# A change to a kernel

A Trainium2 kernel in raw Bass. Each change is traced through the code before it is run; then its result is given, and at the end why.

## The inputs

From the reference program:

~~~python
D_MODEL = 1024
BATCH = 1
SEQ = 1024
DEPTH = 1
DEC_BATCH = 1
DEC_SEQ = 256
PAST_LEN = 128
F32 = jnp.float32
HEAD_DIM = 64
MIX_WIDTH = D_MODEL
N_HEADS_A = MIX_WIDTH // (2 * HEAD_DIM)
WIDTH_A = N_HEADS_A * HEAD_DIM
N_HEADS_B = MIX_WIDTH // (2 * HEAD_DIM)
N_KV_B = N_HEADS_B // 4
WIDTH_B = N_HEADS_B * HEAD_DIM
KV_WIDTH_B = N_KV_B * HEAD_DIM
IN_COLS = 3 * WIDTH_A + WIDTH_B + 2 * KV_WIDTH_B
SPLITS = (WIDTH_A, 2 * WIDTH_A, 3 * WIDTH_A, 3 * WIDTH_A + WIDTH_B, 3 * WIDTH_A + WIDTH_B + KV_WIDTH_B)
DILATED_PATTERNS = ((128, 1), (512, 4), (2048, 16))
ROPE_THETA = 500000.0
ROPE_DIMS_A = HEAD_DIM // 4
AXIAL_THETA = 10000.0
GRID_W = 64
Q_BLOCK = 128
N_GROUPS = 4
EXPERTS_PER_GROUP = 8
N_EXPERTS = N_GROUPS * EXPERTS_PER_GROUP
TOP_K_IN_GROUP = 2
D_EXPERT = D_MODEL // 2
MOE_BLOCK = 128
EPS = 1e-6
NEG = -1e30
kernel_name = 'hybrid_dilated_axial_hmoe_encoder'
_drawn_inputs = setup_inputs
def setup_inputs(seed: int = 0) -> dict:
    key = jax.random.key(seed)
    ks = jax.random.split(key, 26)
    D = D_MODEL
    nrm = jax.random.normal
    return {
        'x_prompt': nrm(ks[0], (BATCH, SEQ, D), F32),
        'x_sample': nrm(ks[1], (DEC_BATCH, DEC_SEQ, D), F32),
        'c_prompt': nrm(ks[2], (BATCH, D), F32),
        'c_sample': nrm(ks[3], (DEC_BATCH, D), F32),
        'ln1_g': 1.0 + 0.05 * nrm(ks[4], (DEPTH, D), F32),
        'ln2_g': 1.0 + 0.05 * nrm(ks[5], (DEPTH, D), F32),
        'w_ada': 0.5 * D ** -0.5 * nrm(ks[6], (DEPTH, D, 6 * D), F32),
        'b_ada': 0.02 * nrm(ks[7], (DEPTH, 6 * D), F32),
        'w_in': D ** -0.5 * nrm(ks[8], (DEPTH, D, IN_COLS), F32),
        'w_out': MIX_WIDTH ** -0.5 * nrm(ks[9], (DEPTH, MIX_WIDTH, D), F32),
        'qn_g': 1.0 + 0.05 * nrm(ks[10], (DEPTH, HEAD_DIM), F32),
        'kn_g': 1.0 + 0.05 * nrm(ks[11], (DEPTH, HEAD_DIM), F32),
        'on_a_g': 1.0 + 0.05 * nrm(ks[12], (DEPTH, WIDTH_A), F32),
        'on_b_g': 1.0 + 0.05 * nrm(ks[13], (DEPTH, WIDTH_B), F32),
        'w_rg': D ** -0.5 * nrm(ks[14], (DEPTH, D, N_GROUPS), F32),
        'b_rg': 0.01 * nrm(ks[15], (DEPTH, N_GROUPS), F32),
        'w_re': D ** -0.5 * nrm(ks[16], (DEPTH, D, N_EXPERTS), F32),
        'b_re': 0.01 * nrm(ks[17], (DEPTH, N_EXPERTS), F32),
        'w1': D ** -0.5 * nrm(ks[18], (DEPTH, N_EXPERTS, D, D_EXPERT), F32),
        'w3': D ** -0.5 * nrm(ks[19], (DEPTH, N_EXPERTS, D, D_EXPERT), F32),
        'w2': D_EXPERT ** -0.5 * nrm(ks[20], (DEPTH, N_EXPERTS, D_EXPERT, D), F32),
        'lnf_g': 1.0 + 0.05 * nrm(ks[21], (D,), F32),
        'w_adaf': 0.5 * D ** -0.5 * nrm(ks[22], (D, 2 * D), F32),
        'b_adaf': 0.02 * nrm(ks[23], (2 * D,), F32),
    }
def setup_inputs(seed=0):
    import zlib
    import numpy as np
    out = dict(_drawn_inputs(seed))
    spreads = {}
    factors = {'ln1_g': 4.974,
     'ln2_g': 3.299,
     'qn_g': 8.0,
     'kn_g': 8.0,
     'on_a_g': 4.43,
     'on_b_g': 4.625,
     'b_rg': 37.895,
     'b_re': 8.0}
    for name, (base, spread) in spreads.items():
        noise = np.random.default_rng([zlib.crc32(name.encode()), seed]).standard_normal(out[name].shape)
        drawn = base * np.exp(spread * noise) if base else spread * noise
        out[name] = jnp.asarray(drawn.astype(out[name].dtype))
    for name, factor in factors.items():
        out[name] = (out[name] * factor).astype(out[name].dtype)
    return out
~~~

## The kernel

This version passes the check below. Parts that the changes do not touch are left out, as marked.

~~~python
from contextlib import ExitStack
import numpy as np
import concourse.bass as bass
from concourse import mybir
F32 = mybir.dt.float32
F32R = mybir.dt.float32r
BF16 = mybir.dt.bfloat16
I32 = mybir.dt.int32
ALU = mybir.AluOpType
ACT = mybir.ActivationFunctionType
AX = mybir.AxisListType
P = 128
D = 1024
KC = D // P
S0, S1 = 1024, 256
T = S0 + S1
NT = T // P
NT0 = S0 // P
HD = 64
NHA = NHB = 8
NKVB = 2
NKH = NHA + NKVB
WA = NHA * HD
IN_COLS = 3 * WA + WA + 2 * NKVB * HD
EPS = 1e-6
NG, EPG, NE, FE = 4, 8, 32, 512
HALF = 512
SCALE = HD ** -0.5
VW = HD + 1
BW = HD + 2
VA = NHA * VW
WIN = 256
NOV = (2 * T) // P - 1
NBLK = NE + NOV
NRAW, NEXTRA = 12, 8
BLOCKS = [(0, 512), (512, 1024), (1024, 1536), (1536, 2048), (2048, 2304)]
class Steps:
    def __init__(self, eng, sem):
        self.eng, self.sem, self.base, self.n = eng, sem, 0, 0
# ... lines 40 to 50 left out
class Memory:
# ... lines 52 to 58 left out
    def sb(self, name, shape, dt=F32):
        return self.ctx.enter_context(self.nc.sbuf_tensor(f"{self.prefix}_{name}", shape, dt))
    def ps(self, name, shape=(P, 512), dt=F32):
        return self.ctx.enter_context(self.nc.psum_tensor(f"{self.prefix}_{name}", list(shape), dt))
    def sem(self, name):
        self.owned.append(self.nc.alloc_semaphore(f"{self.prefix}_{name}"))
        return self.owned[-1]
# ... lines 66 to 72 left out
def stage_modulation(nc, w_hi, w_lo, cT, first, x_all, c_all, w_ada, b_ada, ln1_g, w_in, rope_tab, qn_g, kn_g, mods):
    NR = 10
    WHALF = IN_COLS // 2
    NV, NC, NWC = 2, 2 * KC, 2 * KC
    with ExitStack() as ctx:
# ... lines 78 to 80 left out
        ident = m.sb("ident", [2, 2])
# ... lines 82 to 131 left out
        def _(dve):
# ... lines 133 to 144 left out
            for n in range(NWC):
                k, half = divmod(n, 2)
                cols = slice(half * WHALF, (half + 1) * WHALF)
# ... lines 148 to 179 left out
def stage_projection(nc, w_hi, w_lo, cT, first, x_all, mods, rope_tab, w_ada, b_ada, w_adaf, b_adaf, ln2_g, lnf_g, q_dram, k_dram, v_dram):
    CW, KS, NR = 256, 4, 2
    with ExitStack() as ctx:
# ... lines 183 to 190 left out
        ident = m.sb("ident", [P, P])
# ... lines 192 to 205 left out
        PLACE = (slice(0, 512), slice(512, 1024), None, slice(1024, 1536), slice(1536, 1792))
        vectors = [(w_ada, b_ada, v * D, {4: ln2_g}.get(v)) for v in range(2, 6)] + [(w_adaf, b_adaf, 0, None), (w_adaf, b_adaf, D, lnf_g)]
        PARTS = [(v, part) for v in range(len(vectors)) for part in range(D // CW)]
# ... lines 209 to 213 left out
        PLACES = [(t, n) for t in range(NT) for n in ((3, 4, 0, 1, 2) if t == LAST else (0, 1, 2, 3, 4))]
        PLACE_OF = {place: g for g, place in enumerate(PLACES)}
# ... lines 216 to 227 left out
        def _(sp):
# ... lines 229 to 232 left out
            def load_ring(i):
                part, c = divmod(i, KC // KS)
# ... lines 235 to 240 left out
            def load_bias(i):
                v, part = PARTS[i]
                _, b, c0, norm = vectors[v]
                cols = slice(c0 + part * CW, c0 + (part + 1) * CW)
# ... lines 245 to 251 left out
            def store_row(i):
                v, part = PARTS[i]
# ... lines 254 to 262 left out
            def body(t, b, u, s_next, last):
# ... lines 264 to 270 left out
                for n in order(last):
# ... lines 272 to 284 left out
                    dst, c, w = stores[n]
# ... lines 286 to 289 left out
                    rows = values[:].rearrange("p h d -> p (h d)") if n == 2 else stage[:, PLACE[n]]
# ... lines 291 to 321 left out
        def _(act):
# ... lines 323 to 333 left out
            def body(t, b, u, s_next, last):
                if not last:
                    square(t + 1, 1 - b, u + b)
                for n in order(last):
                    lo, hi = BLOCKS[n]
# ... lines 339 to 435 left out
        def _(pe):
# ... lines 437 to 443 left out
            def modulate(i):
                if i >= NSLOT:
                    return
                part, c = divmod(i, KC // KS)
                pe.wait_ge(ring_loaded[i % NR], 16 * (i // NR + 1))
                if part >= 2 and c == 0:
                    pe.wait_ge(group_added, KS * (part - 1))
# ... lines 451 to 458 left out
            def body(t, b, u, s_next, last):
                pe.wait_ge(hT_ready, t + 1)
                for n in order(last):
                    lo, hi = BLOCKS[n]
                    if PLACE_OF[t, n] >= 4:
                        t0, n0 = PLACES[PLACE_OF[t, n] - 4]
                        pe.wait_ge(bank_read[n0], t0 + 2)
# ... lines 466 to 477 left out
class Ahead:
    def __init__(self, m):
        self.raw, self.ident = m.sb("raw", [P, NRAW, D]), m.sb("ident", [P, P])
        self.gain = m.sb("gain", [P, KC])
        self.raw_loaded, self.w_loaded = m.sems("raw_loaded", NRAW), m.sems("w_loaded", KC)
        self.o_loaded, self.x_loaded, self.gain_loaded = m.sems("o_loaded", 2), m.sems("x_loaded", 2), m.sem("gain_loaded")
    def load_weights(self, sp, w_out, on_a_g, on_b_g, x_all):
        half = P // 2
        sp.dma_start(self.gain[0:half, :], on_a_g.rearrange("(p k) -> p k", k=KC)).then_inc(self.gain_loaded, 16)
        sp.dma_start(self.gain[half:P, :], on_b_g.rearrange("(p k) -> p k", k=KC)).then_inc(self.gain_loaded, 16)
        for k in range(KC):
            sp.dma_start(self.raw[:, k, :], w_out.rearrange("(p k) n -> p k n", k=KC)[:, k, :]).then_inc(self.w_loaded[k], 16)
        for t in range(2):
            sp.dma_start(self.raw[:, KC + 2 + t, :], x_all[t * P:(t + 1) * P, :]).then_inc(self.x_loaded[t], 16)
    def load_o(self, sp, o_dram):
        for t in range(2):
            sp.dma_start(self.raw[:, KC + t, :], o_dram[t * P:(t + 1) * P, :]).then_inc(self.o_loaded[t], 16)
def stage_dilated(nc, ahead, kT_b, kL_b, v2_b, parts_b, qT_b, ident_f, ident, fold, q_dram, k_dram, v_dram, count_tab, branches, y_dram):
    near_dram, far_dram = branches
    HP, STEPS = NHA // 2, NT0 + 1
    LAST = NHA * STEPS
    PAD = 64
    KW = PAD + S0 + PAD + S1
    SAMPLE = PAD + S0 + PAD
# ... lines 502 to 514 stand in the diff
        sc = [m.ps(f"sc{i}") for i in range(2)]
# ... lines 516 to 525 stand in the diff
        block = ctx.enter_context(nc.Block())
        def turns(i):
# ... lines 528 to 533 stand in the diff
            return range(i, i + 1) if i < 7 else range(2 * i - 7, 2 * i - 5)
# ... lines 535 to 543 stand in the diff
            sp.wait_ge(pads_made, 5)
            sp.dma_start(v_near[64:P, 0].rearrange("p h d -> p (h d)"), va[0:64, :]).then_inc(v_loaded, 16)
            sp.dma_start(v_near[:, 1:NT0].rearrange("p t h d -> p t (h d)"), va[64:S0 - 64, :].rearrange("(t p) n -> p t n", p=P)
                         ).then_inc(v_loaded, 16)
            sp.dma_start(v_near[0:64, NT0].rearrange("p h d -> p (h d)"), va[S0 - 64:S0, :]).then_inc(v_loaded, 16)
            for g in range(2):
                sp.dma_start(v_far[:, 4 * g:4 * g + 4].rearrange("p c h d -> p c (h d)"),
# ... lines 551 to 570 stand in the diff
                    sp.dma_start(far_dram[g * 512:(g + 1) * 512, h, :].rearrange("(p c) d -> p c d", c=4),
                                 ob[:, b, 4 * g:4 * g + 4, 1, :]).then_inc(stored[b], 16)
                sp.dma_start(near_dram[0:S0, h, :].rearrange("(t p) d -> p t d", p=P), ob[:, b, 0:NT0, 0, :]).then_inc(stored[b], 16)
# ... lines 574 to 580 stand in the diff
            pool.memset(v_near[:, 0], 0.0).then_inc(pads_made, 1)
# ... lines 582 to 588 stand in the diff
                pool.wait_ge(q_hi, h + 1)
                pool.tensor_tensor(parts_q[:, h % 2, :, 1, :], q[:, :, cols], parts_q[:, h % 2, :, 0, :].bitcast(F32), ALU.subtract
                                   ).then_inc(q_lo, 1)
            for kv in range(NKVB):
                pool.wait_ge(b_hi, 2 * kv + 1)
                pool.tensor_tensor(parts_k[:, kv, :, 2, :], k[:, :, kv * HD:(kv + 1) * HD], parts_k[:, kv, :, 0, :].bitcast(F32), ALU.subtract
                                   ).then_inc(b_lo, 1)
                if kv == 0:
                    pool.wait_ge(b_hi, 2)
                    pool.tensor_tensor(parts_b[:, :, 1, :].rearrange("p (t a) d -> p t a d", a=2), q[:, 0:4, P:2 * P].rearrange("p t (a d) -> p t a d", d=HD),
                                       parts_b[:, :, 0, :].rearrange("p (t a) d -> p t a d", a=2).bitcast(F32), ALU.subtract).then_inc(b_lo, 1)
            pool.wait_ge(b_hi, 4)
            for kv in range(NKVB):
                step = pool.tensor_tensor(v2_b[:, :, kv, 1, :], q[:, :, kv * HD:(kv + 1) * HD], v2_b[:, :, kv, 0, :].bitcast(F32),
                                          ALU.subtract)
            step.then_inc(b_lo, 1)
# ... lines 605 to 611 stand in the diff
                for c in range(2):
                    step = act.copy(parts_k[:, h % 2, :, c, :], k[:, :, cols])
                step.then_inc(k_hi, 1)
                act.wait_ge(q_loaded[h // 2], 16)
                act.copy(parts_q[:, h % 2, :, 0, :], q[:, :, cols]).then_inc(q_hi, 1)
            def split_hi_b(kv):
                act.wait_ge(kv_loaded, 32)
                act.wait_ge(turned, NGR * (NHA - 1 + kv))
                for c in range(2):
                    step = act.copy(parts_k[:, kv, :, c, :], k[:, :, kv * HD:(kv + 1) * HD])
                step.then_inc(b_hi, 1)
                if kv == 0:
                    act.wait_ge(qb_loaded, 16)
                    act.copy(parts_b[:, :, 0, :].rearrange("p (t a) d -> p t a d", a=2), q[:, 0:4, P:2 * P].rearrange("p t (a d) -> p t a d", d=HD)).then_inc(b_hi, 1)
                    return
                for i in range(NKVB):
                    step = act.copy(v2_b[:, :, i, 0, :], q[:, :, i * HD:(i + 1) * HD])
                step.then_inc(b_hi, 1)
            def keep_turned(h, i):
                n = NGR * h + i
                what, t0, w = turns(i)
                act.wait_ge(turned, n + 1)
                if i == 0 and h >= 2:
                    act.wait_ge(scores_ready, STEPS * (h - 1))
                if what == 2:
# ... lines 637 to 642 stand in the diff
                    act.copy(kL[:, h % 2, c:c + w * P], gp[n % 2][:, 0:w * P]).then_inc(turn_kept, 1)
            def keep_turned_b(i):
                n = NGR * NHA + i
                kv, what, t0 = TURNS_B[i]
                act.wait_ge(turned, n + 1)
                if what == "q":
                    act.copy(qT_b[:].rearrange("p h t -> p (h t)"), gp[n % 2][:]).then_inc(turn_kept, 1)
                    return
                dst = kT_b if what == "k" else kL_b
                if kv is None:
                    act.copy(dst[:, :, S0:T], gp[n % 2][:].rearrange("p (k t) -> p k t", k=NKVB)).then_inc(turn_kept, 1)
                else:
                    act.copy(dst[:, kv, t0 * P:(t0 + 4) * P], gp[n % 2][:]).then_inc(turn_kept, 1)
            def exp(n):
                h, i = divmod(n, STEPS)
                act.wait_ge(masked, n + 1)
                if n >= 2:
                    act.wait_ge(tp_ready, n - 1)
                for x in range(2):
                    step = act.activation(prob[:, n % 2, x, :], s[:, n % 2, x, :], ACT.Exp, bias=ob[:, h % 2, i, x, HD + 1:BW], scale=-1.0)
                step.then_inc(exped, 1)
            act.wait_ge(zeros_made, 1)
            act.activation(warm[:], zeros[:, 0:1], ACT.Exp)
            split_hi(0)
            act.wait_ge(pads_made, 5)
# ... lines 668 to 689 left out
        def _(dve):
            dve.wait_ge(id_made, 2)
            dve.tensor_copy(ident[:], ident_f[:]).then_inc(id_ready, 1)
            dve.tensor_tensor(fold[:], ident_f[:, 0:HD], ident_f[:, HD:P], ALU.add).then_inc(id_ready, 1)
            dve.memset(parts_k[:, :, :, 3, :].bitcast(F32), 0.0).then_inc(pads_made, 1)
            for z in (kT, kL):
                dve.memset(z[:, :, 0:PAD].bitcast(F32), 0.0)
                dve.memset(z[:, :, PAD + S0:SAMPLE].bitcast(F32), 0.0).then_inc(pads_made, 1)
            def mask(n):
                h, i = divmod(n, STEPS)
                if n == 0:
                    dve.wait_ge(counts_loaded, 16)
                if i == 0 and h >= 2:
                    dve.wait_ge(stored[h % 2], 64 * (h // 2))
                dve.wait_ge(scores_ready, n + 1)
                if n >= 2:
                    dve.wait_ge(exped, n - 1)
                for x in range(2):
                    if i == NT0:
                        table = 5 + x
                    elif x == 0:
                        table = 0 if i == 0 else 2 if i == NT0 - 1 else 1
                    else:
                        table = 3 + i // 4
                    step = dve.tensor_tensor_reduce(s[:, n % 2, x, :], sc[n % 2][:, x * WIN:(x + 1) * WIN], counts[:, table, :], -SCALE, 3e38,
                                                    ALU.add, ALU.min, ob[:, h % 2, i, x, HD + 1:BW])
                step.then_inc(masked, 1)
            def keep_pT(n):
                dve.wait_ge(tp_ready, n + 1)
                if n >= 2:
                    dve.wait_ge(pv_ready, n - 1)
                dve.tensor_copy(pT[:, n % 2].rearrange("p c t -> p (c t)"), tp[n % 2][:]).then_inc(pT_kept, 1)
            def keep_o(g):
                h, j = divmod(g, 3)
                dve.wait_ge(pv_ready, 3 * (g + 1))
                dve.tensor_copy(ob[:, h % 2, 3 * j:3 * j + 3, :, 0:VW],
                                op[g % 2][:, 0:6 * VW].rearrange("p (s x d) -> p s x d", x=2, d=VW)).then_inc(o_kept, 1)
            mask(0)
            mask(1)
            for n in range(LAST):
                if n + 2 < LAST:
                    mask(n + 2)
                keep_pT(n)
                if n >= 3 and n % 3 == 1:
                    keep_o(n // 3 - 1)
            keep_o(LAST // 3 - 1)
        @block.tensor
        def _(pe):
# ... lines 738 to 744 stand in the diff
                    if what == 2:
                        src = parts_q[:, h % 2, t0 + t].rearrange("p a d -> p (a d)")
                    elif what == 0:
                        src = parts_k[:, h % 2, t0 + t, 0:2].rearrange("p a d -> p (a d)")
                    else:
                        src = parts_k[:, h % 2, t0 + t, 2:4].rearrange("p a d -> p (a d)")
                    mm = pe.transpose(gp[n % 2][:, t * P:(t + 1) * P].bitcast(F32R), src, ident[:])
                mm.then_inc(turned, 1)
            def turn_b(i):
                n = NGR * NHA + i
                kv, what, t0 = TURNS_B[i]
                pe.wait_ge(b_lo, 2 if what == "q" else 1 if kv == 0 else 3)
                pe.wait_ge(turn_kept, n - 1)
                for j in range(4):
                    of, t = (j // 2, NT0 + j % 2) if kv is None else (kv, t0 + j)
                    if what == "q":
                        src = parts_b[:, j].rearrange("p a d -> p (a d)")
                    elif what == "k":
                        src = parts_k[:, of, t, 0:2].rearrange("p a d -> p (a d)")
                    else:
                        src = parts_k[:, of, t, 2:4].rearrange("p a d -> p (a d)")
                    mm = pe.transpose(gp[n % 2][:, j * P:(j + 1) * P].bitcast(F32R), src, ident[:])
                mm.then_inc(turned, 1)
            def scores(n):
                h, i = divmod(n, STEPS)
                b = h % 2
                if i == 0:
                    pe.wait_ge(turn_kept, NGR * (h + 1))
# ... lines 773 to 788 stand in the diff
                if n >= 2:
                    pe.wait_ge(pT_kept, n - 1)
                for j in range(4):
                    mm = pe.transpose(tp[n % 2][:, j * P:(j + 1) * P], prob[:, n % 2, j // 2, (j % 2) * P:(j % 2 + 1) * P], ident_f[:])
                mm.then_inc(tp_ready, 1)
            def values(n):
                h, i = divmod(n, STEPS)
                g = n // 3
                pe.wait_ge(pT_kept, n + 1)
                if n == 0:
                    pe.wait_ge(v_loaded, 16 * 6)
                if n % 3 == 0 and g >= 2:
                    pe.wait_ge(o_kept, g - 1)
# ... lines 802 to 811 left out
                mm.then_inc(pv_ready, 1)
            pe.wait_ge(id_ready, 2)
            pe.wait_ge(pads_made, 5)
# ... lines 815 to 818 left out
            for n in range(LAST):
# ... lines 820 to 822 left out
                p_transposes(n)
                if h + 1 < NHA:
                    for j in turns_at(i):
                        turn(h + 1, j)
                else:
                    for j in turns_b_at(i):
                        turn_b(j)
# ... lines 830 to 836 stand in the diff
    MAIN = [tile < NT0 for tile in TILES]
    UNITS = [(t, kv) for t in range(NT) for kv in range(NKVB)]
    STEPS = [(u, hh) for u, (t, _) in enumerate(UNITS) for hh in (range(G) if MAIN[t] else (None,))]
    LAST, NU = len(STEPS), len(UNITS)
    FIRST_OF = {u: min(n for n, (w, _) in enumerate(STEPS) if w == u) for u in range(NU)}
    END_OF = {u: max(n for n, (w, _) in enumerate(STEPS) if w == u) + 1 for u in range(NU)}
    def chunks(u):
        return (NT0, 0) if MAIN[UNITS[u][0]] else (2, NT0)
    def before(t):
        return sum(MAIN[:t])
    def branch_loads(t):
        return sum(32 if MAIN[i] else 16 for i in range(t % 2, t + 1, 2))
    with ExitStack() as ctx:
        m = Memory(nc, ctx, "gqa")
        q = m.sb("q", [P, 2, WA])
        parts, qT = (parts0, m.sb("parts", [P, NHB, 2, HD], F32R)), (qT0, m.sb("qT", [P, G, P], F32R))
        s, prob = m.sb("s", [P, 2, S0]), m.sb("prob", [P, 2, S0])
        p_hi, p_lo = m.sb("p_hi", [P, 2, NT0, G, P], F32R), m.sb("p_lo", [P, 2, NT0, G, P], F32R)
        oT = m.sb("oT", [P, 2, G, P])
        neg_max, den, rden = m.sb("neg_max", [P, 2, G]), m.sb("den", [P, 4, G]), m.sb("rden", [P, 2, G])
        o = m.sb("o", [P, 2, 2, WA])
# ... lines 858 to 863 stand in the diff
        tp = [m.ps(f"tp{i}") for i in range(2)]
        ot, gp = m.ps("ot"), m.ps("gp")
        names = ("consts", "mso_ready", "rso_ready", "normed", "q_hi", "q_lo", "used", "qT_kept", "scores_ready", "masked", "exped",
                 "pv_ready", "oT_kept", "rden_ready", "o_ready", "gapped", "weighted", "summed", "rsum_ready", "merged", "lowest")
        (consts, mso_ready, rso_ready, normed, q_hi, q_lo, used, qT_kept, scores_ready, masked, exped, pv_ready, oT_kept, rden_ready,
         o_ready, gapped, weighted, summed, rsum_ready, merged, lowest) = (m.sem(n) for n in names)
        tp_ready, hi_kept, lo_kept = m.sems("tp_ready", 2), m.sems("hi_kept", 2), m.sems("lo_kept", 2)
        q_loaded, stored, joined, parts_loaded = (m.sems("q_loaded", 2), m.sems("stored", 2), m.sems("joined", 2),
# ... lines 872 to 882 left out
        def halves(dst, u, hh, half):
# ... lines 884 to 886 left out
            return (dst[:, u % 2, 0:2, 2 * half:2 * half + 2, :], tp[half][:].rearrange("p (h c t) -> p c h t", h=2, t=P))
        @block.sync
        def _(sp):
            def load_q(t):
                sp.dma_start(q[:, t % 2, :], q_dram[TILES[t] * P:(TILES[t] + 1) * P, WA:2 * WA]).then_inc(q_loaded[t % 2], 16)
            def load_branches(t):
                rows = slice(TILES[t] * P, (TILES[t] + 1) * P)
                sp.dma_start(near[:, t % 2], near_dram[rows]).then_inc(parts_loaded[t % 2], 16)
                if MAIN[t]:
                    sp.dma_start(far[:, t % 2], far_dram[rows]).then_inc(parts_loaded[t % 2], 16)
            load_q(1)
            load_branches(0)
# ... lines 899 to 904 stand in the diff
                        sp.wait_ge(stored[b], 16)
                    ahead.load_o(sp, o_dram)
                if t + 1 < NT:
                    if t >= 1:
                        sp.wait_ge(merged, t)
                    load_branches(t + 1)
                sp.wait_ge(normed, 2 * t + 1)
                sp.dma_start(o_dram[TILES[t] * P:(TILES[t] + 1) * P, 0:WA], o[:, t % 2, 0, :]).then_inc(joined[t % 2], 16)
                if t + 3 < NT:
                    sp.wait_ge(q_lo, t + 1)
                    load_q(t + 3)
                sp.wait_ge(normed, 2 * t + 2)
                sp.dma_start(o_dram[TILES[t] * P:(TILES[t] + 1) * P, WA:2 * WA], o[:, t % 2, 1, :]).then_inc(stored[t % 2], 16)
# ... lines 918 to 927 stand in the diff
                if t >= 2:
                    pool.wait_ge(used, TURN["q", 2 * (t - 2) + 1] + 1)
                pool.tensor_copy(parts[t % 2][:, :, 0, :], v).then_inc(q_hi, 1)
                pool.wait_ge(q_hi, t)
                pool.tensor_tensor(parts[t % 2][:, :, 1, :], v, parts[t % 2][:, :, 0, :].bitcast(F32), ALU.subtract).then_inc(q_lo, 1)
            def join(t):
                b = t % 2
                pool.wait_ge(weighted, before(t) + 1)
                pool.tensor_tensor(near[:, b, :, 0:VW], near[:, b, :, 0:VW], weight[:, 0, :].unsqueeze(2).to_broadcast([P, NHA, VW]), ALU.mult)
                pool.tensor_tensor(far[:, b, :, 0:VW], far[:, b, :, 0:VW], weight[:, 1, :].unsqueeze(2).to_broadcast([P, NHA, VW]), ALU.mult
                                   ).then_inc(summed, 1)
                pool.wait_ge(summed, 2 * before(t) + 1)
                pool.tensor_tensor(near[:, b, :, 0:VW], near[:, b, :, 0:VW], far[:, b, :, 0:VW], ALU.add).then_inc(summed, 1)
            def divide(t):
# ... lines 942 to 945 left out
                pool.tensor_tensor(o[:, b, 0, :].rearrange("p (h d) -> p h d", d=HD), near[:, b, :, 0:HD],
                                   rsum[:].unsqueeze(2).to_broadcast([P, NHA, HD]), ALU.mult).then_inc(merged, 1)
# ... lines 948 to 967 left out
        def _(act):
            def exp(n):
                u, hh = STEPS[n]
                act.wait_ge(masked, n + 1)
                if n >= 2:
                    act.wait_ge(tp_ready[1], n - 1)
                if hh is not None:
                    act.activation(prob[:, n % 2, :], s[:, n % 2, :], ACT.Exp, bias=neg_max[:, u % 2, hh:hh + 1], scale=-1.0,
                                   accum_out=den[:, u % 4, hh:hh + 1]).then_inc(exped, 1)
# ... lines 977 to 1018 left out
        def _(dve):
# ... lines 1020 to 1031 left out
            def keep_lo(n):
                u, hh = STEPS[n]
                for half in range(2):
                    dve.wait_ge(hi_kept[half], n + 1)
                    lo, src = halves(p_lo, u, hh, half)
                    hi, _ = halves(p_hi, u, hh, half)
# ... lines 1038 to 1110 left out
        def _(pe):
# ... lines 1112 to 1138 left out
            def values(u, part, of):
# ... lines 1140 to 1146 left out
                lo, hi = part * n_ch // of, (part + 1) * n_ch // of
# ... lines 1148 to 1191 left out
def stage_output(nc, ahead, w1, w3, logits, o_dram, x_all, mods, w_rg, b_rg, w_re, b_re,
                 x1, h2_dram):
    NL = NG + NE
    with ExitStack() as ctx:
        m = Memory(nc, ctx, "out")
        w_hi, w_lo = m.sb("w_hi", [P, KC, D], F32R), m.sb("w_lo", [P, KC, D], F32R)
        ring, ring_loaded, gain, ident = ahead.raw, ahead.raw_loaded, ahead.gain, ahead.ident
# ... lines 1199 to 1272 left out
        def _(act):
            act.wait_ge(gain_loaded, 32)
            act.sem_inc(h2_stored, 16)
            def weights_hi(i):
                c, k = divmod(i, KC)
                cols = slice(c * HALF, (c + 1) * HALF)
# ... lines 1279 to 1305 left out
        def _(dve):
            dve.sem_inc(logits_kept, 1)
            def weights_lo(i):
                c, k = divmod(i, KC)
                cols = slice(c * HALF, (c + 1) * HALF)
# ... lines 1311 to 1396 left out
def stage_route(nc, extra, extra_loaded, w2, w3, logits, gates, slots, tokens, overflow):
# ... lines 1398 to 1400 left out
    with ExitStack() as ctx:
# ... lines 1402 to 1412 left out
        v1, v2, v3 = (m.sb(n, [P, NT]) for n in ("v1", "v2", "v3"))
# ... lines 1414 to 1419 left out
        before = m.sb("before", [P, NT + 1, NE], BF16)
# ... lines 1421 to 1428 left out
        own_sem, consts, subbed, exped, d_ready, e_ready, sel_ready, pos_ready, places_ready, tokens_ready = (
# ... lines 1430 to 1451 left out
        def _(sp):
            for n in range(NEXTRA):
                w, k = (w2[0], FE // P) if n < NEXTRA // 2 else (w3[1], KC)
                rows = slice(n, n + 1) if n < NEXTRA // 2 else slice(2 * n - NEXTRA, 2 * n - NEXTRA + 2)
# ... lines 1456 to 1565 left out
def stage_experts(nc, raw, raw_loaded, extra, extra_loaded, tokens, h2_dram, w1, w3, w2, y_dram):
    FC = FE // P
    CH, NSPL = D, 6
    with ExitStack() as ctx:
        m = Memory(nc, ctx, "exp")
        w_hi, w_lo = m.sb("w_hi", [P, NSPL, CH], F32R), m.sb("w_lo", [P, NSPL, CH], F32R)
        rows = m.sb("rows", [P, 2], I32)
# ... lines 1573 to 1577 left out
        ident = m.sb("ident", [P, P])
        pa, pb, thp = m.ps("pa"), m.ps("pb"), m.ps("thp")
        py, txp = m.ps("py", (P, D)), m.ps("txp", (P, D))
# ... lines 1581 to 1624 left out
        def _(sp):
            def body(e, b=None, turn=None):
                for c in chunks(e):
# ... lines 1628 to 1630 left out
                    dst, loaded, _ = raw_at(e, c)
# ... lines 1632 to 1811 left out
def stage_overflow(nc, tokens, overflow, h2_dram, w1, w3, w2, y_dram):
    FC = FE // P
    with ExitStack() as ctx:
        m = Memory(nc, ctx, "ovf")
        w1_sb, w3_sb, w2_sb = m.sb("w1", [P, KC, FE]), m.sb("w3", [P, KC, FE]), m.sb("w2", [P, FC, D])
        rows = m.sb("rows", [P, 1], I32)
        xg, xT = m.sb("xg", [P, D]), m.sb("xT", [P, KC, P])
        u, hm, hT, y = m.sb("u", [P, FE]), m.sb("hm", [P, FE]), m.sb("hT", [P, FC, P]), m.sb("y", [P, D])
        ident = m.sb("ident", [P, P])
        pa, pb, thp = m.ps("pa"), m.ps("pb"), m.ps("thp")
        py, txp = m.ps("py", (P, D)), m.ps("txp", (P, D))
# ... lines 1823 to 1905 left out
def stage_combine(nc, raw, gates, slots, x1, y_dram, mods, out):
    NY, NM, AHEAD = 3, 3, 4
    with ExitStack() as ctx:
# ... lines 1909 to 1913 left out
        rows = m.sb("rows", [P, NT, 2], I32)
        ident, gate = m.sb("ident", [P, P]), m.sb("gate", [P, NT, 2, P])
        mix = [m.ps(f"mix{i}", (P, D)) for i in range(NM)]
        names = ("eps_made", "id_made", "rows_ready", "gate_ready", "mixed", "gated", "x2_ready", "ms_ready", "rstd_ready", "scaled", "res_ready")
        (eps_made, id_made, rows_ready, gate_ready, mixed, gated, x2_ready, ms_ready, rstd_ready, scaled, res_ready) = (m.sem(n) for n in names)
# ... lines 1919 to 2016 left out
def hybrid_encoder_kernel(nc, x_all, c_all, ln1_g, ln2_g, w_ada, b_ada, w_in, w_out, qn_g, kn_g, on_a_g, on_b_g,
# ... lines 2018 to 2022 left out
    branches = scratch("near", (T, NHA, BW)), scratch("far", (S0, NHA, BW))
    o, h2 = scratch("o", (T, D)), scratch("h2", (T, D))
    y = scratch("y", (NBLK * P, D))
    with ExitStack() as ctx:
# ... lines 2027 to 2029 left out
        stage_modulation(nc, w_hi, w_lo, cT, first, x_all, c_all, w_ada, b_ada, ln1_g, w_in, rope_tab, qn_g, kn_g, mods)
        stage_projection(nc, w_hi, w_lo, cT, first, x_all, mods, rope_tab, w_ada, b_ada, w_adaf, b_adaf, ln2_g, lnf_g, q, k, v)
    late = ExitStack()
    ahead = Ahead(Memory(nc, late, "ahead"))
    with ExitStack() as ctx:
        m = Memory(nc, ctx, "kv")
        kT, kL, v2 = m.sb("kT", [P, NKVB, T], F32R), m.sb("kL", [P, NKVB, T], F32R), m.sb("v2", [P, NT, NKVB, 2, HD], F32R)
# ... lines 2037 to 2043 stand in the diff
        logits, gates = m.sb("logits", [P, NT, NG + NE]), m.sb("gates", [P, 2, NT])
        slots, tokens = m.sb("slots", [P, 2, NT], I32), m.sb("tokens", [P, NBLK], I32)
        overflow = m.sb("overflow", [1, NOV + 1], I32)
        with ExitStack() as ring_ctx:
            raw, raw_loaded = ahead.raw, ahead.raw_loaded
            stage_output(nc, ahead, w1, w3, logits, o, x_all, mods, w_rg, b_rg, w_re, b_re,
                         x1, h2)
# ... lines 2051 to 2053 left out
            stage_experts(nc, raw, raw_loaded, extra, extra_loaded, tokens, h2, w1, w3, w2, y)
# ... lines 2055 to 2063 left out
    for S in (S0, S1):
# ... lines 2065 to 2103 left out
~~~

## The check

Each version is built for the chip and then run in the instruction-level simulator with its race detector on. The run must end, and the outputs must be finite and agree with the reference within bounds. A version can fail by a data race, a semaphore race, a deadlock, NaN or inf, wrong values, a read of memory that it has not written, or a refusal by the build. The simulator fills memory that was never written with NaN and refuses most reads of bytes that still belong to an earlier tile.

## Change 1, to the kernel above

~~~diff
--- before.py
+++ after.py
@@ -502,13 +502,16 @@
     NGR = STEPS
     with ExitStack() as ctx:
         m = Memory(nc, ctx, "dil")
-        rows = ahead.raw[:].rearrange("p s d -> p (s d)")
-        q, k = (rows[:, i * NT * WA:(i + 1) * NT * WA].rearrange("p (t n) -> p t n", n=WA) for i in range(2))
+        flat = ahead.raw[:].rearrange("p s d -> p (s d)")
+        sizes = (NT * 2 * P, NT * 2 * P, 7 * WIN, WIN, (NT0 + 1) * VA)
+        q, k, counts, zeros, v_near = (flat[:, sum(sizes[:i]):sum(sizes[:i + 1])] for i in range(len(sizes)))
+        q, k = (z.rearrange("p (t n) -> p t n", n=2 * P) for z in (q, k))
+        counts, v_near = counts.rearrange("p (n w) -> p n w", w=WIN), v_near.rearrange("p (t h d) -> p t h d", h=NHA, d=VW)
+        far_k, far_l = m.sb("far_k", [P, 2, 4, WIN], F32R), m.sb("far_l", [P, 2, 4, WIN], F32R)
         parts_k = m.sb("parts_k", [P, 2, NT, 4, HD], F32R)
         parts_q = m.sb("parts_q", [P, 2, NT, 2, HD], F32R)
         qT, kT, kL = m.sb("qT", [P, 2, T], F32R), m.sb("kT", [P, 2, KW], F32R), m.sb("kL", [P, 2, KW], F32R)
-        v_near, v_far, v_sam = m.sb("v_near", [P, NT0 + 1, NHA, VW]), m.sb("v_far", [P, NT0, NHA, VW]), m.sb("v_sam", [P, 2, NHA, VW])
-        counts, zeros = rows[:, 2 * NT * WA:2 * NT * WA + 7 * WIN].rearrange("p (n w) -> p n w", w=WIN), rows[:, 2 * NT * WA + 7 * WIN:]
+        v_far, v_sam = m.sb("v_far", [P, NT0, NHA, VW]), m.sb("v_sam", [P, 2, NHA, VW])
         s, prob, pT = m.sb("s", [P, 2, 2, WIN]), m.sb("prob", [P, 2, 2, WIN]), m.sb("pT", [P, 2, 4, P])
         ob = m.sb("ob", [P, 2, STEPS, 2, BW])
         warm = m.sb("warm", [P, 1])
@@ -516,10 +519,10 @@
         tp = [m.ps(f"tp{i}") for i in range(2)]
         op = [m.ps(f"op{i}") for i in range(2)]
         gp = [m.ps(f"gp{i}") for i in range(2)]
-        names = ("id_made", "id_ready", "zeros_made", "pads_made", "zeros_stored", "counts_loaded", "v_loaded", "kv_loaded",
+        names = ("id_made", "id_ready", "zeros_made", "pads_made", "counts_loaded", "v_loaded", "kv_loaded",
                  "qb_loaded", "k_hi", "q_hi", "k_lo", "q_lo", "b_hi", "b_lo", "turned", "turn_kept", "scores_ready", "masked",
                  "exped", "tp_ready", "pT_kept", "pv_ready", "o_kept")
-        (id_made, id_ready, zeros_made, pads_made, zeros_stored, counts_loaded, v_loaded, kv_loaded, qb_loaded, k_hi, q_hi,
+        (id_made, id_ready, zeros_made, pads_made, counts_loaded, v_loaded, kv_loaded, qb_loaded, k_hi, q_hi,
          k_lo, q_lo, b_hi, b_lo, turned, turn_kept, scores_ready, masked, exped, tp_ready, pT_kept, pv_ready, o_kept
          ) = (m.sem(n) for n in names)
         q_loaded, k_loaded, stored = m.sems("q_loaded", HP), m.sems("k_loaded", HP), m.sems("stored", 2)
@@ -528,6 +531,10 @@
             return i // 3, 4 * (i % 3), min(4, NT - 4 * (i % 3))
         TURNS_B = [(0, "k", 0), (0, "k", 4), (0, "low", 0), (0, "low", 4), (0, "q", 0), (1, "k", 0), (1, "k", 4), (1, "low", 0),
                    (1, "low", 4), (None, "k", NT0), (None, "low", NT0)]
+        def far_copy(h, i):
+            what, t0, w = turns(i)
+            dst = (far_k, far_l)[what][:, h % 2, :, t0 * P // 4:(t0 + w) * P // 4]
+            return dst, gp[(NGR * h + i) % 2][:, 0:w * P].rearrange("p (m c) -> p c m", c=4)
         def turns_at(i):
             return range((3 * i + 1) // 2, (3 * i + 4) // 2) if i < 6 else ()
         def turns_b_at(i):
@@ -535,9 +542,12 @@
         @block.sync
         def _(sp):
             def load_heads(hp):
-                cols = slice(hp * P, (hp + 1) * P)
-                sp.dma_start(k[:, :, cols], k_dram[:, cols].rearrange("(t p) n -> p t n", p=P)).then_inc(k_loaded[hp], 16)
-                sp.dma_start(q[:, :, cols], q_dram[:, cols].rearrange("(t p) n -> p t n", p=P)).then_inc(q_loaded[hp], 16)
+                cols, at = slice(hp * P, (hp + 1) * P), slice(hp % 2 * P, (hp % 2 + 1) * P)
+                if hp >= 2:
+                    sp.wait_ge(k_lo, 2 * hp - 2)
+                    sp.wait_ge(q_lo, 2 * hp - 2)
+                sp.dma_start(k[:, :, at], k_dram[:, cols].rearrange("(t p) n -> p t n", p=P)).then_inc(k_loaded[hp], 16)
+                sp.dma_start(q[:, :, at], q_dram[:, cols].rearrange("(t p) n -> p t n", p=P)).then_inc(q_loaded[hp], 16)
             load_heads(0)
             sp.dma_start(counts.rearrange("p n w -> p (n w)"), count_tab).then_inc(counts_loaded, 16)
             va = v_dram[:, 0:VA]
@@ -551,20 +561,18 @@
                              va[g * 512:(g + 1) * 512, :].rearrange("(p c) n -> p c n", c=4)).then_inc(v_loaded, 16)
             sp.dma_start(v_sam[:].rearrange("p t h d -> p t (h d)"), va[S0:T, :].rearrange("(t p) n -> p t n", p=P)
                          ).then_inc(v_loaded, 16)
-            for hp in range(1, HP):
-                load_heads(hp)
-            sp.wait_ge(zeros_made, 1)
-            sp.dma_start(y_dram[NE * P:NBLK * P, :].rearrange("(p b) (r d) -> p (b r) d", p=P, d=WIN),
-                         zeros[:].unsqueeze(1).to_broadcast([P, NOV * D // WIN, WIN])).then_inc(zeros_stored, 16)
+            load_heads(1)
             for h in range(NHA):
                 b = h % 2
-                if h == 2:
-                    sp.wait_ge(k_lo, 2)
+                if h in (1, 3):
+                    load_heads(2 + h // 2)
+                if h == 4:
+                    sp.wait_ge(k_lo, 6)
                     sp.dma_start(k[:, :, 0:P], k_dram[:, WA:WA + P].rearrange("(t p) n -> p t n", p=P)).then_inc(kv_loaded, 16)
-                    sp.wait_ge(q_lo, 2)
+                    sp.wait_ge(q_lo, 6)
                     sp.dma_start(q[:, :, 0:P], v_dram[:, VA:VA + P].rearrange("(t p) n -> p t n", p=P)).then_inc(kv_loaded, 16)
-                if h == 4:
-                    sp.wait_ge(q_lo, 4)
+                if h == 6:
+                    sp.wait_ge(q_lo, 8)
                     sp.dma_start(q[:, 0:4, P:2 * P], q_dram[0:P, WA:2 * WA].rearrange("p (t n) -> p t n", n=P)).then_inc(qb_loaded, 16)
                 for g in range(2):
                     sp.wait_ge(o_kept, 3 * h + 2 + g)
@@ -574,7 +582,6 @@
                 sp.dma_start(near_dram[S0:T, h, :].rearrange("(t p) d -> p t d", p=P), ob[:, b, NT0, :, :]).then_inc(stored[b], 16)
             for b in range(2):
                 sp.wait_ge(stored[b], 64 * (NHA // 2))
-            sp.wait_ge(zeros_stored, 16)
         @block.gpsimd
         def _(pool):
             make_identity(nc, pool, ident_f, id_made)
@@ -582,7 +589,7 @@
             pool.memset(v_near[:, NT0], 0.0).then_inc(pads_made, 1)
             pool.memset(zeros[:], 0.0).then_inc(zeros_made, 1)
             for h in range(NHA):
-                cols = slice(h * HD, (h + 1) * HD)
+                cols = slice(h % 4 * HD, (h % 4 + 1) * HD)
                 pool.wait_ge(k_hi, h + 1)
                 pool.tensor_tensor(parts_k[:, h % 2, :, 2, :], k[:, :, cols], parts_k[:, h % 2, :, 0, :].bitcast(F32), ALU.subtract
                                    ).then_inc(k_lo, 1)
@@ -605,7 +612,7 @@
         @block.scalar
         def _(act):
             def split_hi(h):
-                cols = slice(h * HD, (h + 1) * HD)
+                cols = slice(h % 4 * HD, (h % 4 + 1) * HD)
                 act.wait_ge(k_loaded[h // 2], 16)
                 if h >= 2:
                     act.wait_ge(turned, NGR * (h - 1))
@@ -637,6 +644,8 @@
                     act.copy(qT[:, h % 2, t0 * P:(t0 + w) * P], gp[n % 2][:, 0:w * P]).then_inc(turn_kept, 1)
                     return
                 c = SAMPLE if t0 == NT0 else PAD + t0 * P
+                if t0 < NT0:
+                    act.copy(*far_copy(h, i))
                 if what == 0:
                     act.copy(kT[:, h % 2, c:c + w * P], gp[n % 2][:, 0:w * P]).then_inc(turn_kept, 1)
                 else:
@@ -738,7 +747,7 @@
             def turn(h, i):
                 n = NGR * h + i
                 what, t0, w = turns(i)
-                pe.wait_ge(q_lo if what == 2 else k_lo, h + 1)
+                pe.wait_ge(q_lo if what == 2 else k_lo if what else k_hi, h + 1)
                 if n >= 2:
                     pe.wait_ge(turn_kept, n - 1)
                 for t in range(w):
@@ -773,16 +782,19 @@
                 if n >= 2:
                     pe.wait_ge(masked, n - 1)
                 for x in range(2):
+                    near_keys = slice(SAMPLE, SAMPLE + WIN) if i == NT0 else slice(i * P, i * P + WIN)
+                    hi, lo = kT[:, b, near_keys], kL[:, b, near_keys]
                     if i == NT0:
-                        rows, keys = slice(S0 + x * P, S0 + (x + 1) * P), slice(SAMPLE, SAMPLE + WIN)
+                        rows = slice(S0 + x * P, S0 + (x + 1) * P)
                     elif x == 0:
-                        rows, keys = slice(i * P, (i + 1) * P), slice(i * P, i * P + WIN)
+                        rows = slice(i * P, (i + 1) * P)
                     else:
                         g, c = divmod(i, 4)
-                        rows, keys = slice(g * 512 + c, (g + 1) * 512, 4), slice(PAD + c, PAD + S0, 4)
+                        rows = slice(g * 512 + c, (g + 1) * 512, 4)
+                        hi, lo = far_k[:, b, c, :], far_l[:, b, c, :]
                     out = sc[n % 2][:, x * WIN:(x + 1) * WIN]
-                    pe.matmul(out, qT[:, b, rows], kT[:, b, keys], start=True, stop=False)
-                    mm = pe.matmul(out, qT[:, b, rows], kL[:, b, keys], start=False, stop=True)
+                    pe.matmul(out, qT[:, b, rows], hi, start=True, stop=False)
+                    mm = pe.matmul(out, qT[:, b, rows], lo, start=False, stop=True)
                 mm.then_inc(scores_ready, 1)
             def p_transposes(n):
                 pe.wait_ge(exped, n + 1)
@@ -830,7 +842,7 @@
                 if n:
                     values(n - 1)
             values(LAST - 1)
-def stage_grouped(nc, ahead, w_out, on_a_g, on_b_g, x_all, kT, kL, v2, parts0, qT0, ident_f, ident, fold, q_dram, branches, o_dram):
+def stage_grouped(nc, y_dram, ahead, w_out, on_a_g, on_b_g, x_all, kT, kL, v2, parts0, qT0, ident_f, ident, fold, q_dram, branches, o_dram):
     near_dram, far_dram = branches
     G = NHB // NKVB
     TILES = (0, 1, 2, NT0, 3, 4, NT0 + 1, 5, 6, 7)
@@ -858,6 +870,8 @@
         near, far = m.sb("near", [P, 2, NHA, BW]), m.sb("far", [P, 2, NHA, BW])
         low, gap, weight = m.sb("low", [P, NHA]), m.sb("gap", [P, 2, NHA]), m.sb("weight", [P, 2, NHA])
         rsum = m.sb("rsum", [P, NHA])
+        zeros = m.sb("zeros", [P, WIN])
+        zeros_made, zeros_stored = m.sem("zeros_made"), m.sem("zeros_stored")
         zero, neghalf = m.sb("zero", [P, 1]), m.sb("neghalf", [P, 1])
         osq, mso, rso = m.sb("osq", [P, WA]), m.sb("mso", [P, 2]), m.sb("rso", [P, 2])
         sc = [m.ps(f"sc{i}", (P, S0)) for i in range(2)]
@@ -899,6 +913,13 @@
             load_q(2)
             ahead.load_weights(sp, w_out, on_a_g, on_b_g, x_all)
             for t in range(NT):
+                if t == 1:
+                    sp.wait_ge(zeros_made, 1)
+                if t >= 1:
+                    past = slice(NE + (t - 1) * NOV // (NT - 1), NE + t * NOV // (NT - 1))
+                    sp.dma_start(y_dram[past.start * P:past.stop * P, :].rearrange("(p b) (r d) -> p (b r) d", p=P, d=WIN),
+                                 zeros[:].unsqueeze(1).to_broadcast([P, (past.stop - past.start) * D // WIN, WIN])
+                                 ).then_inc(zeros_stored, 16)
                 if t == 4:
                     for b in range(2):
                         sp.wait_ge(joined[b], 16)
@@ -918,10 +939,12 @@
             for b in range(2):
                 sp.wait_ge(stored[b], 16 * (NT // 2))
                 sp.wait_ge(joined[b], 16 * (NT // 2))
+            sp.wait_ge(zeros_stored, 16 * (NT - 1))
         @block.gpsimd
         def _(pool):
             pool.memset(zero[:], 0.0).then_inc(consts, 1)
             pool.memset(neghalf[:], -0.5).then_inc(consts, 1)
+            pool.memset(zeros[:], 0.0).then_inc(zeros_made, 1)
             def split_q(t):
                 pool.wait_ge(q_loaded[t % 2], 16 * ((t - 1) // 2 + 1 if t % 2 else t // 2))
                 v = q[:, t % 2, :].rearrange("p (h d) -> p h d", d=HD)
@@ -2037,7 +2060,7 @@
         partsB, qTB = m.sb("parts", [P, NHB, 2, HD], F32R), m.sb("qT", [P, NHB // NKVB, P], F32R)
         ident_f, ident, fold = ahead.ident, m.sb("ident", [P, P], F32R), m.sb("fold", [P, HD])
         stage_dilated(nc, ahead, kT, kL, v2, partsB, qTB, ident_f, ident, fold, q, k, v, count_tab, branches, y)
-        stage_grouped(nc, ahead, w_out, on_a_g, on_b_g, x_all, kT, kL, v2, partsB, qTB, ident_f, ident, fold, q, branches, o)
+        stage_grouped(nc, y, ahead, w_out, on_a_g, on_b_g, x_all, kT, kL, v2, partsB, qTB, ident_f, ident, fold, q, branches, o)
     with ExitStack() as ctx:
         m = Memory(nc, ctx, "route")
         x1 = m.sb("x1", [P, NT * D])
~~~

### Trace

1. The hunks, in order.
 - Dilated buffers: `ahead.raw` is re-cut into q, k, counts, zeros and v_near. `far_k` and `far_l` are new, and the separate `v_near` tensor goes.
 - Semaphore names: `zeros_stored` leaves both the name list and the target list.
 - `far_copy` is a new helper reading `gp`.
 - `load_heads` writes q and k in two column slots, with waits on `k_lo` and `q_lo`.
 - The sync loop spreads the head loads over h = 1 and 3. The kv loads move to h = 4 and qb to h = 6. The zero store and its final wait go.
 - Pool and ACT column slices become `h % 4`.
 - `keep_turned` gains an unsignalled copy.
 - `turn` waits on `k_hi` for what = 0.
 - `scores` reads `far_k`/`far_l` for the far branch.
 - `stage_grouped` gets `y_dram`, a `zeros` tile, two semaphores and nine zero stores.

2. Raw layout. The sizes are 2560, 2560, 1792, 256 and 9·520 = 4680 elements, summing to 11848. `raw` has 12·1024 = 12288, so every view fits and none overlap. The two generators unpack five and two values, and `for z in (q, k)` evaluates its tuple before the rebind. `v_near` is p, t, h, d with 9·8·65 = 4680 elements, which matches.

3. Space. Stage-persistent tensors: raw 49152, ident 512, gain 32, kT/kL/v2 30720, parts 4096, qT 2048, ident 512, fold 256, together 87328 bytes. Dilated: parts_k 20480, parts_q 10240, qT 10240, kT+kL 22528, v_far 16640, v_sam 4160, s+prob+pT 12288, ob 9504, far_k+far_l 16384, warm 4, giving 122468. The total is 209796 against about 212992 usable. The old stage held v_near's 18720 in place of 16384, so it was larger; the new one shrinks by 2336. Grouped comes to about 203.6 thousand bytes including the added 1024, some 9 KB clear. No overflow appears.

4. `v_near` in raw: who writes it first? Pool memsets `v_near[:, 0]` and `v_near[:, NT0]`, each incrementing `pads_made`. DVE adds one for parts_k and two for kT/kL, totalling 5. SP waits `pads_made, 5` before the three v_near loads, so the partial-tile loads follow the zero fill. `v_loaded` still counts 3 + 2 + 1 = 6 loads, the `16 * 6` that `values` waits for.

5. Two-slot heads. Head h uses columns `h % 4 * HD`; head pair hp lands at `hp % 2 * P`. Heads 4 and 5 read columns 0:128 and pair 2 writes 0:128; heads 6 and 7 match pair 3 at 128:256. Does pair 2 overwrite data still being read? It waits `k_lo` ≥ 2 and `q_lo` ≥ 2. Each `k_lo` step follows Pool's `k_hi` wait, so both the ACT and Pool reads of heads 0 and 1 are over. Pair 3 waits for 4, covering heads 2 and 3. The kv load into `k[:, :, 0:P]` waits `k_lo` 6, and v into q waits `q_lo` 6, covering heads 4 and 5. qb goes to columns 128:256 after `q_lo` 8, covering heads 6 and 7. All of these exclude the earlier readers.

6. Can the later loads deadlock? Pair 2 is issued after head 0's stores, which need `o_kept` 3. DVE makes that at n = 10, behind `mask(12)`, which needs `exped` 11. `split_hi(4)` waits `turned` ≥ 27, reached at `turn(2, 8)`. `turns_at(5)` is range(8, 9), so that turn comes at h = 1, i = 5, n = 14, after `p_transposes(14)` and so after `exp(14)`. The ACT call sites are left out. Wherever ACT blocks on pair 2, though, a placement ahead of `exp(14)` would already have hung on the `turned` wait. So `exp(10)`, and with it the load, lies earlier.

7. The same for the rest. Pair 3 needs `o_kept` 9, made at n = 28 behind `exped` 29; `split_hi(6)` needs `turned` 45, reached at n = 32. At SP h = 4, `k_lo` 6 is head 5's, whose split needs `turned` 36 and pair 2 only. At h = 6, `q_lo` 8 is head 7's, needing `turned` 54 and pair 3. Mask waits on `stored` for heads 4 to 7 need stores of heads 2 to 5. Of these turns of the sync loop only h = 3 and h = 4 themselves hold new waits, for heads 3 and 5, which are split before their own scores. No cycle closes.

8. The `k_hi` wait in `turn`. For what = 0 the source is `parts_k[..., 0:2]`, both written by ACT, with `k_hi` on the second copy; ACT is strict FIFO in the Trainium skill's PSUM page. Pool only reads slot 0 and writes slot 2, so there is no clash with PE. Reuse: ACT's head h+2 copy waits `turned` ≥ 9(h+1), which includes the low turns still gated by `k_lo`. Pool's read of slot 0 is therefore also past.

9. `far_copy` by hand. i = 0: what 0, t0 0, w 4; the destination is `far_k[:, b, :, 0:128]`, shape [128, 4, 128]. The source is `gp[:, 0:512]` as p c m with c = 4, also [128, 4, 128]. i = 1 fills 128:256. i = 2 has t0 = 8 = NT0 and skips. i = 3 and 4 fill `far_l`; what = 2 returns earlier. Element (c, m) is token 4m + c, exactly the old `slice(PAD + c, PAD + S0, 4)` in order, 256 keys. The copy reads PSUM from ACT and writes F32R SBUF, a legal pairing as in the next copy.

10. Ordering of the far buffers. The new copy has no increment, but the next ACT copy increments `turn_kept` and the queue is FIFO, so its completion covers the earlier copy. PE waits `turn_kept, NGR * (h + 1)` before a head's scores. Overwriting slot h % 2 is guarded at i = 0 by `scores_ready` ≥ 9(h−1), all of head h−2. Bank reuse: turn n waits `turn_kept` n−1, after the read of turn n−2 in the same bank. No race remains.

11. `scores`. For i = NT0 both x use sample keys. For x = 0, keys are i·128 to i·128 + 256, as before. For x = 1, i = 7: g = 1, c = 3, rows from 515 by 4, and `far_k[:, b, 3, :]`, width 256. The hi and lo matmuls keep their start/stop flags. Values agree.

12. Zero stores. NOV = 19 and NT−1 = 9. Boundaries (t·19)//9 run 0, 2, 4, 6, 8, 10, 12, 14, 16, 19, covering blocks 32 to 50 once. For t = 1: 256 rows split as p 128, b 2, r 4, d 256 gives [128, 8, 256]; the broadcast is 2·1024/256 = 8. For t = 9: 3 blocks give 12 on both sides. Pool memsets the grouped `zeros`, SP waits `zeros_made` at t = 1, and the tile is never rewritten. The only `zeros_stored` wait is for 16·9 = 144, the complete total, so sharing it among in-flight DMAs is unambiguous. The DMA page's warning concerns intermediate counts.

13. Left-behind uses. `zeros_stored` has no printed reader in dilated. The dilated `zeros` still feeds `warm` after `zeros_made`. Grouped's weight loads overwrite raw only after the dilated block, whose loads all have consumers. The y stores finish before the grouped block ends, ahead of the experts.

14. Forecast: no fault was found. The riskiest new access is pair 2 overwriting q and k columns 0:128, closed by `sp.wait_ge(k_lo, 2 * hp - 2)` and its `q_lo` twin. Residual doubt rests on the left-out ACT schedule and `values` lines. A pass is expected.

Verdict before the run: it passes the check (chance of passing: 90 in 100).

### Result

The version passed the check. It also gave the right result on a Trainium2 chip.

## Why change 1 passed

A near version failed with a data race:

~~~text
PsumBankConflict: PSUM bank conflict (core 0): Activation READ(dil_gp0) and the earlier DVE READ(dil_gp0) both use PSUM bank 6, partitions 0-31, and nothing orders them: the earlier instruction is DVE instruction #455 and engine Activation is only synchronized with DVE instructions through #454.
Prior Instruction I-4273 : DVE TensorCopy wait:S[dil_turned]>=1 out=[dt.float32r@dil_far_k_set:[[2048, 128], [256, 4], [1, 128]]] in=[dt.float32@dil_gp0_set:[[512, 128], [1, 4], [4, 128]]]  update:S[dil_far_kept]++1
[cut]
~~~

From that version to this one (the hunks that bear on the fault; 4 others are left out):

~~~diff
--- before.py
+++ after.py
@@ -532,5 +532,4 @@
         TURNS_B = [(0, "k", 0), (0, "k", 4), (0, "low", 0), (0, "low", 4), (0, "q", 0), (1, "k", 0), (1, "k", 4), (1, "low", 0),
                    (1, "low", 4), (None, "k", NT0), (None, "low", NT0)]
-        FIRST_FAR = (0, 1, 3, 4)
         def far_copy(h, i):
             what, t0, w = turns(i)
@@ -646,5 +645,5 @@
                     return
                 c = SAMPLE if t0 == NT0 else PAD + t0 * P
-                if h and t0 < NT0:
+                if t0 < NT0:
                     act.copy(*far_copy(h, i))
                 if what == 0:
@@ -735,7 +734,4 @@
                 dve.tensor_copy(ob[:, h % 2, 3 * j:3 * j + 3, :, 0:VW],
                                 op[g % 2][:, 0:6 * VW].rearrange("p (s x d) -> p s x d", x=2, d=VW)).then_inc(o_kept, 1)
-            for i in FIRST_FAR:
-                dve.wait_ge(turned, i + 1)
-                dve.tensor_copy(*far_copy(0, i)).then_inc(far_kept, 1)
             mask(0)
             mask(1)
@@ -755,6 +751,4 @@
                 if n >= 2:
                     pe.wait_ge(turn_kept, n - 1)
-                    if h == 0 and i - 2 in FIRST_FAR:
-                        pe.wait_ge(far_kept, FIRST_FAR.index(i - 2) + 1)
                 for t in range(w):
                     if what == 2:
@@ -786,6 +780,4 @@
                 if i == 0:
                     pe.wait_ge(turn_kept, NGR * (h + 1))
-                if n == 0:
-                    pe.wait_ge(far_kept, len(FIRST_FAR))
                 if n >= 2:
                     pe.wait_ge(masked, n - 1)
~~~

The fragile place is the second read in PSUM of each key transpose with `t0 < NT0`. Such a turned key tile in `gp` is now read twice: once for `far_k`/`far_l` and once for `kT`/`kL`. Both reads stay on one engine: `act.copy(*far_copy(h, i))` stands directly before the existing copy. That copy's `.then_inc(turn_kept, 1)` comes behind the far copy in the same in-order queue. PE reuses a bank only after `pe.wait_ge(turn_kept, n - 1)`.

The near version gave head 0's far copies to DVE. `dve.wait_ge(turned, i + 1)` and ACT's `act.wait_ge(turned, n + 1)` were met by the same increment, so both engines could read one bank at once. The message names this: I-4273, a DVE TensorCopy waiting for `dil_turned` >= 1, reads `dil_gp0`, as does an Activation instruction, in bank 6. For i = 0 the ACT reader is the `kT` copy (likely; its instruction is cut). `far_kept` held PE back, but it did not order ACT against DVE.

The deciding rule comes from the message and from the Trainium skill's PSUM page: two engines may not access one bank × quadrant together, reads against reads included. On trn2 the page measured an error and wrong data. The near version on a chip: not run.

The trace in hindsight. The forecast was right. Step 10 decided it: "the next ACT copy increments `turn_kept`", so one engine does both `gp` reads and PE reuses a bank only afterwards. The trace did not ask about two engines reading one bank; step 14 ranked the q and k overwrite as riskiest instead.

Recounted and confirmed: 209796 bytes, the nine zero stores over blocks 32 to 50, and turn (2, 8) at n = 14. Step 6 argued from the `turned` wait because the ACT call sites are left out, and step 14 kept a doubt there; the pass settles that doubt for the simulator, and the chip gave the right result. Step 10 also takes completion order from the FIFO queue, a little more than the page states.

To carry over. When a second copy out of a PSUM bank is added, check which engine performs each read: two engines released by the same semaphore can collide in a bank and quadrant even when both only read, and a wait on the producer for both readers does not order them against each other.
